# A change to a kernel

A Trainium2 kernel in Tile. Each change is traced through the code before it is run; then its result is given, and at the end why.

## The inputs

From the reference program:

~~~python
D_MODEL = 1024
BATCH = 1
SEQ = 1024
DEPTH = 2
GRID_W = 64
CTX_LEN = 256
N_MIXERS = 3
Q_BLOCK = 128
ROPE_THETA = 10000.0
LN_EPS = 1e-5
RMS_EPS = 1e-6
D_FF = 4 * D_MODEL
MLA_HEADS = 8
MLA_Q_RANK = 512
MLA_KV_RANK = 256
MLA_NOPE = 128
MLA_ROPE = 64
MLA_V = 128
NA_HEADS = 16
NA_HEAD_DIM = D_MODEL // NA_HEADS
NA_WIN_ROWS = 8
NA_WIN_COLS = 16
GQA_HEAD_DIM = 128
GQA_Q_HEADS = D_MODEL // GQA_HEAD_DIM
GQA_KV_HEADS = GQA_Q_HEADS // 4
GQA_GROUP = GQA_Q_HEADS // GQA_KV_HEADS
kernel_name = "hybrid_mla_na_gqa_dit_trunk"
_drawn_inputs = setup_inputs
def setup_inputs(seed: int = 0) -> dict:
    key = jax.random.key(seed)
    ks = iter(jax.random.split(key, 32))
    beta = (8.0 * DEPTH) ** -0.25
    n_a = len(range(0, DEPTH, N_MIXERS))
    n_b = len(range(1, DEPTH, N_MIXERS))
    n_c = len(range(2, DEPTH, N_MIXERS))
    D = D_MODEL
    def nrm(shape, s=1.0):
        return jax.random.normal(next(ks), shape, jnp.float32) * s
    def w(shape, fan_in, g=1.0):
        return nrm(shape, g * fan_in ** -0.5)
    def gain(shape):
        return 1.0 + nrm(shape, 0.05)
    return {
        "x": nrm((BATCH, SEQ, D)),
        "c": nrm((BATCH, D)),
        "ctx": nrm((BATCH, CTX_LEN, D)),
        "c_ctx": nrm((D,)),
        "ada_w": w((DEPTH, D, 6 * D), D),
        "ada_b": nrm((DEPTH, 6 * D), 0.02),
        "ln1_g": gain((DEPTH, D)),
        "ln1_b": nrm((DEPTH, D), 0.02),
        "ln2_g": gain((DEPTH, D)),
        "ln2_b": nrm((DEPTH, D), 0.02),
        "mlp_w1": w((DEPTH, D, D_FF), D),
        "mlp_w2": w((DEPTH, D_FF, D), D_FF, beta),
        "mla_w_dq": w((n_a, D, MLA_Q_RANK), D),
        "mla_q_norm": gain((n_a, MLA_Q_RANK)),
        "mla_w_uq": w((n_a, MLA_Q_RANK, MLA_HEADS * (MLA_NOPE + MLA_ROPE)), MLA_Q_RANK),
        "mla_w_dkv": w((n_a, D, MLA_KV_RANK + MLA_ROPE), D),
        "mla_kv_norm": gain((n_a, MLA_KV_RANK)),
        "mla_w_ukv": w((n_a, MLA_KV_RANK, MLA_HEADS * (MLA_NOPE + MLA_V)), MLA_KV_RANK),
        "mla_w_o": w((n_a, MLA_HEADS * MLA_V, D), MLA_HEADS * MLA_V, beta),
        "na_w_qkv": w((n_b, D, 3 * NA_HEADS * NA_HEAD_DIM), D),
        "na_b_qkv": nrm((n_b, 3 * NA_HEADS * NA_HEAD_DIM), 0.02),
        "na_rpb": nrm((n_b, NA_HEADS, 2 * NA_WIN_ROWS - 1, 2 * NA_WIN_COLS - 1), 0.1),
        "na_w_o": w((n_b, NA_HEADS * NA_HEAD_DIM, D), NA_HEADS * NA_HEAD_DIM, beta),
        "gqa_w_qkv": w((n_c, D, (GQA_Q_HEADS + 2 * GQA_KV_HEADS) * GQA_HEAD_DIM), D),
        "gqa_q_norm": gain((n_c, GQA_HEAD_DIM)),
        "gqa_k_norm": gain((n_c, GQA_HEAD_DIM)),
        "gqa_w_o": w((n_c, GQA_Q_HEADS * GQA_HEAD_DIM, D), GQA_Q_HEADS * GQA_HEAD_DIM, beta),
    }
def setup_inputs(seed=0):
    import zlib
    import numpy as np
    out = dict(_drawn_inputs(seed))
    spreads = {}
    factors = {'mla_w_dq': 2.907,
     'mla_q_norm': 8.0,
     'mla_w_uq': 2.906,
     'mla_kv_norm': 8.0,
     'na_b_qkv': 8.0,
     'na_rpb': 22.166}
    for name, (base, spread) in spreads.items():
        noise = np.random.default_rng([zlib.crc32(name.encode()), seed]).standard_normal(out[name].shape)
        drawn = base * np.exp(spread * noise) if base else spread * noise
        out[name] = __import__('jax').numpy.asarray(drawn.astype(out[name].dtype))
    for name, factor in factors.items():
        out[name] = (out[name] * factor).astype(out[name].dtype)
    return out
~~~

## The kernel

This version passes the check below. Parts that the changes do not touch are left out, as marked.

~~~python
import math
from contextlib import ExitStack
import numpy as np
import concourse.bass as bass
import concourse.tile as tile
from concourse import mybir
from concourse.masks import make_identity
F32 = mybir.dt.float32
F32R = mybir.dt.float32r
AF = mybir.ActivationFunctionType
ALU = mybir.AluOpType
AX = mybir.AxisListType.X
PSUM = bass.MemoryType.PSUM
DRAM = bass.MemoryType.DRAM
P = 128
D = 1024
KD = 8
# ... lines 18 to 20 left out
GR = [(0, 256), (256, 512), (768, 512)]
ALPHA = math.sqrt(2.0)
# ... lines 23 to 26 left out
NFF = 32
# ... lines 28 to 33 left out
class Trunk:
# ... lines 35 to 39 left out
    def f(self, ap):
        return ap.bitcast(F32)
# ... lines 42 to 44 left out
        nc.vector.tensor_tensor(lo, ps, self.f(hi), op=ALU.subtract)
    def split_sb(self, hi, lo, src, hi_eng="act", lo_eng="pool"):
        nc = self.nc
        h = nc.scalar.copy(hi, src) if hi_eng == "act" else nc.vector.tensor_copy(hi, src)
        e = nc.gpsimd if lo_eng == "pool" else nc.vector
        return h, e.tensor_tensor(lo, src, self.f(hi), op=ALU.subtract)
    def mm3(self, out, ah, al, bh, bl, first, last, more=False):
        mm = self.nc.tensor.matmul
        mm(out, lhsT=ah, rhs=bh, start=first, stop=False, skip_group_check=more)
        mm(out, lhsT=ah, rhs=bl, start=False, stop=False, skip_group_check=more)
        return mm(out, lhsT=al, rhs=bh, start=False, stop=last, skip_group_check=more)
# ... lines 56 to 64 left out
        self.dp = es.enter_context(tc.tile_pool(name="dram", bufs=1, space=DRAM))
        self.wp = es.enter_context(tc.tile_pool(name="wring", bufs=1))
# ... lines 67 to 91 left out
    def bank(self, tag, name, shape=(P, 512)):
        return self.psp.tile(list(shape), F32, tag=tag, bufs=2 if tag == "t" else 3, name=name)
    def wload(self, src, shape, nm, hi_eng="act", lo_eng="pool"):
        raw = self.wp.tile(shape, F32, tag="raw", bufs=3, name=f"raw{nm}")
        self.nc.sync.dma_start(raw, src)
        h = self.wp.tile(shape, F32R, tag="wh", bufs=2, name=f"wh{nm}")
        lo = self.wp.tile(shape, F32R, tag="wl", bufs=2, name=f"wl{nm}")
        self.split_sb(h, lo, raw, hi_eng, lo_eng)
        return h, lo
    def mods(self, pool, l, g, early=None):
        nc, a = self.nc, self.a
        box = {}
        first = (l, g) == (0, 0)
# ... lines 105 to 107 left out
        def step(k, hv=0):
            if k == 0:
                box["ps"] = self.bank("u", f"mps{l}{g}{hv}")
            ps = box["ps"]
            if first:
                if k % 2 == 0:
                    w = box["w"] = early(k // 2, hv)
                    src = a["ada_w"][l, k * P:(k + 2) * P, 0:2048].rearrange("(k p) (j c) -> p k j c", p=P, c=512)
                    for kk in range(2):
                        nc.sync.dma_start(w[:, kk], src[:, kk, hv::2, :])
                parts = [box["w"][:, k % 2, j, :] for j in range(2)]
            else:
                w = pool.tile([P, 2048], F32, tag="adaw", bufs=2, name=f"adaw{l}{g}{k}")
                nc.sync.dma_start(w, a["ada_w"][l, k * P:(k + 1) * P, g * 2048:(g + 1) * 2048])
                parts = [w[:, j * 512:(j + 1) * 512] for j in range(4)]
            for j, x in enumerate(parts):
                nc.tensor.matmul(ps[32 * j:32 * j + 32, :], lhsT=self.sT[:, k, :], rhs=x,
                                 start=(k == 0), stop=(k == KD - 1), tile_position=(0, 32 * j))
        def fin(hv=0):
# ... lines 127 to 134 left out
            nc.vector.tensor_tensor(row, box["ps"][0:n, :], bt, op=ALU.add)
            pt = self.bank("t", f"mpt{l}{g}{hv}", (P, 4, P))
# ... lines 137 to 185 left out
        e.tensor_tensor(t1, src, c2, op=ALU.mult)
# ... lines 187 to 196 left out
    def p1(self, es):
# ... lines 198 to 200 left out
        with ExitStack() as q:
            cqp = q.enter_context(tc.tile_pool(name="cqp", bufs=1, reuse_waits="tile"))
# ... lines 203 to 211 left out
            first = self.mods(ap, 0, 0, early)
# ... lines 213 to 216 left out
            with ExitStack() as s:
                wp = s.enter_context(tc.tile_pool(name="wdq", bufs=1))
# ... lines 219 to 225 left out
                for k in range(KD):
                    w = self.wp.tile([P, 832], F32, tag="raw", bufs=3, name=f"wr{k}")
                    ld = nc.sync.dma_start(w, a["wdqkv"][k])
                    h = wp.tile([P, 832], F32R, name=f"wdh{k}")
                    lo = wp.tile([P, 832], F32R, name=f"wdl{k}")
# ... lines 231 to 242 left out
                for sg in range(5):
# ... lines 244 to 250 left out
                    hh, hl = [], []
                    for k in range(KD):
# ... lines 253 to 255 left out
                        lo = wp.tile([P, 256], F32R, tag="hl", bufs=9, name=f"hl{sg}{k}")
# ... lines 257 to 259 left out
                    for tt in range(2):
# ... lines 261 to 265 left out
                        for k in range(KD):
                            wh, wl = wq[k]
                            f0, l0 = k == 0, k == KD - 1
# ... lines 269 to 272 left out
                        st = wp.tile([P, 4], F32, tag="st", bufs=3, name=f"st{t}")
# ... lines 274 to 291 left out
                        pt = self.bank("t", f"pt{t}", (P, 4, P))
# ... lines 293 to 296 left out
                        pt = self.bank("t", f"pu{t}", (P, 4, P))
# ... lines 298 to 302 left out
    def p1b(self):
# ... lines 304 to 308 left out
        with tc.tile_pool(name="p1b", bufs=1, reuse_waits="tile") as sp:
            def pe(hg):
                h, lo = self.wload(a["wuqp"][hg], [P, 4, 256], f"p{hg}")
                for g, (o, n) in enumerate(GR):
# ... lines 313 to 329 left out
                    for hh in range(4):
                        pt = self.bank("t", f"qt{hg}{g}{hh}", (P, 4, P))
# ... lines 332 to 339 left out
            def nope(pr):
                h, lo = self.wload(a["wuqn"][pr], [P, 4, 256], f"n{pr}")
# ... lines 342 to 357 left out
    def attn0(self):
        nc, tc, a = self.nc, self.tc, self.a
        self.od = [self.dp.tile([P, H0, 256], F32, name=f"od{i}") for i in range(5)]
        with ExitStack() as es:
            ap, v0, kp, qp, sp, v1 = (es.enter_context(tc.tile_pool(name=n, bufs=1, reuse_waits="tile"))
                                      for n in ("at0a", "at0v", "at0k", "at0q", "at0", "at0w"))
            def proj(pr):
                wh, wl = self.wload(a["wukv"][pr], [P, 2, 512], f"kv{pr}")
# ... lines 366 to 400 left out
            def softmax(h, t, q, kt, gks):
# ... lines 402 to 404 left out
                st = sp.tile([P, 6], F32, tag="st", bufs=8, name=f"st{h}{t}")
                p = sp.tile([P, NTOK], F32, tag="p", bufs=5, name=f"p{h}{t}")
                for i, gk in enumerate(gks):
# ... lines 408 to 410 left out
                    ph, pl = (x[:, 2, :] for x in self.ck[gk])
# ... lines 412 to 426 left out
            def pv(h, h2, pair, ps_, nb, vs):
                po = self.bank("u", f"po{h}{pair}", (P, 256))
                hs = slice(h2 * P, (h2 + 1) * P)
                for b in range(0, nb, 2):
                    pt = self.bank("t", f"pt{h}{pair}{b}", (P, 2, 2, P))
# ... lines 432 to 435 left out
                    th = sp.tile([P, 2, 256], F32R, tag="th", bufs=6, name=f"th{h}{pair}{b}")
                    tl = sp.tile([P, 2, 256], F32R, tag="tl", bufs=6, name=f"tl{h}{pair}{b}")
# ... lines 438 to 444 left out
            nxt = proj(0)
            todo = list(nxt[2])
            pend = None
            extra = [f for g in range(3) for f in self.mods(ap, 1, g)]
            for h in range(H0):
                pr, h2 = divmod(h, 2)
                if h2 == 0:
                    for f in todo:
                        f()
                    ks, vs, _, todo = nxt
                    todo = list(todo)
                    if pr + 1 < 4:
                        nxt = proj(pr + 1)
# ... lines 458 to 461 left out
                for pair in range(5):
                    pl = [softmax(h, t, qs_[grp_of(t)[0]], ks[h2], [0] if pair == 0 else [0, 1, 2])
# ... lines 464 to 476 left out
    def bcast(self, pool, src, nm, tag=None):
# ... lines 478 to 480 left out
    def normalise(self, pool, t, z, xh, halves=None, parts=1):
        nc = self.nc
        st = pool.tile([P, 2, 6], F32, tag="bn", bufs=2, name=f"bn{t}")
# ... lines 484 to 494 left out
    def to_hT(self, pool, tag, xhs, pair, hs, nm):
# ... lines 496 to 498 left out
        for k2 in range(KD // 2):
            pt = self.bank("t", f"ht{nm}{pair}{k2}", (P, 2, 256))
            for c in range(2):
                for i in range(2):
                    k = k2 * 2 + c
                    nc.tensor.transpose(pt[:, c, i * P:(i + 1) * P], xhs[i][:, k * P:(k + 1) * P], self.ident)
            for c in range(2):
                k = k2 * 2 + c
                tmp = pool.tile([P, tag[1]], F32, tag=tag[0], bufs=3, name=f"htmp{nm}{pair}{k}")[:, 0:256]
                nc.scalar.activation(tmp, pt[:, c, :], AF.Identity, scale=hs[:, 0, k:k + 1], bias=hs[:, 1, k:k + 1])
                h, lo = hT[k]
                self.split_sb(h[:, off:off + 256], lo[:, off:off + 256], tmp, hi_eng="dve", lo_eng="pool" if k % 2 else "dve")
    def to_hF(self, xhs, pair, hs, nm):
        nc = self.nc
        g, off = grp_of(pair * 2)
        if g not in self.hf:
            self.hf[g] = self.hfp.tile([P, KD, GR[g][1]], F32, name=f"hf{nm}{g}")
        for k2 in range(KD // 2):
            pt = self.bank("t", f"ht{nm}{pair}{k2}", (P, 2, 256))
            for c in range(2):
                for i in range(2):
                    k = k2 * 2 + c
                    nc.tensor.transpose(pt[:, c, i * P:(i + 1) * P], xhs[i][:, k * P:(k + 1) * P], self.ident)
            for c in range(2):
                k = k2 * 2 + c
                nc.scalar.activation(self.hf[g][:, k, off:off + 256], pt[:, c, :], AF.Identity,
                                     scale=hs[:, 0, k:k + 1], bias=hs[:, 1, k:k + 1])
    def hT_tiles(self, g, pair, nm):
        n = GR[g][1]
        key = (nm, g)
        pool = self.hp0 if g == 0 else self.hp
        if key not in self.hT:
            self.hT[key] = [tuple(pool.tile([P, n], F32R, tag=f"hT{g}_{k}_{b}", bufs=1, name=f"hT{nm}{g}{k}{b}")
                                  for b in range(2)) for k in range(KD)]
        return self.hT[key]
    def wo(self, l, w_dram, resid, hsi, nm, pools=None):
        nc, tc, a = self.nc, self.tc, self.a
        pairs = list(range(5)) if l == 0 else list(range(1, 5))
        self.x1 = {}
        with ExitStack() as es:
            def pool(n):
                return es.enter_context(tc.tile_pool(name=f"{n}{l}", bufs=1, reuse_waits="tile"))
            wp, op = pools or (pool("wow"), pool("woo"))
            sp = pool("wo")
            w = []
            def load_w(k):
                wr = self.wp.tile([P, D], F32, tag="raw", bufs=3, name=f"wor{l}{k}")
                nc.sync.dma_start(wr, w_dram[k * P:(k + 1) * P, :])
                h = wp.tile([P, D], F32R, name=f"woh{l}{k}")
                lo = wp.tile([P, D], F32R, name=f"wol{l}{k}")
                self.split_sb(h, lo, wr, lo_eng="pool" if k % 2 else "dve")
                w.append((h, lo))
            def load_o(t):
                pair, i = divmod(t, 2)
                o = self.wp.tile([P, KD, P], F32, tag="raw", bufs=3, name=f"or{l}{t}")
                nc.sync.dma_start(o, self.od[pair][:, :, i * P:(i + 1) * P])
                oh = op.tile([P, KD, P], F32R, tag="oh", bufs=2, name=f"oh{l}{t}")
                ol = op.tile([P, KD, P], F32R, tag="ol", bufs=2, name=f"ol{l}{t}")
                self.split_sb(oh, ol, o, lo_eng="dve")
                return oh, ol
            gates, os_ = {}, {}
# ... lines 560 to 563 left out
            if l == 1:
                lg = self.bcast(sp, a["ln2_g"][0], "wolg")
                lb = self.bcast(sp, a["ln2_b"][0], "wolb")
            def load_x(t):
                x = sp.tile([P, D], F32, tag="xr", bufs=4, name=f"xr{l}{t}")
                nc.sync.dma_start(x, resid(t))
                if l == 1:
                    nc.gpsimd.tensor_tensor(x, x, lg, op=ALU.mult)
                    nc.vector.tensor_tensor(x, x, lb, op=ALU.add)
                return x
            def mm(t, o, pys, k):
                for n in range(2):
                    ns = slice(n * 512, (n + 1) * 512)
                    self.mm3(pys[n], o[0][:, k, :], o[1][:, k, :], w[k][0][:, ns], w[k][1][:, ns],
                             k == 0, k == KD - 1)
            def banks(t):
                return [self.bank("ud"[n], f"py{l}{t}{n}") for n in range(2)]
            for pair in pairs:
                v = 1 if pair == 0 else 0
                if v not in gates:
                    gates[v] = self.bcast(sp, self.grow[l][0][v], f"g1{l}{v}", "gate")
                xhs = []
                for i in range(2):
# ... lines 587 to 636 stand in the diff
            split("S2")
# ... lines 638 to 752 stand in the diff
        pairs = list(range(5)) if l == 0 else list(range(1, 5))
        with ExitStack() as es:
            def pool(n, st=es, **kw):
                return st.enter_context(tc.tile_pool(name=f"{n}{l}", bufs=1, reuse_waits="tile", **kw))
            up, yp, ep = pool("du"), pool("dy"), pool("de")
            top = ExitStack()
            rp, xp = pool("dr", top), pool("dx", top)
            y = {t: yp.tile([P, D], F32, name=f"y{l}{t}") for p in pairs for t in (2 * p, 2 * p + 1)}
            gates, aff = {}, []
            def gate(v):
                if v not in gates:
                    gates[v] = self.bcast(ep, self.grow[l][1][v], f"g2{l}{v}", f"row{v}")
                return gates[v]
            def weights(bi, fs):
                ws = []
                for i, f in enumerate(fs):
                    wr = self.wp.tile([P, D], F32, tag="raw", bufs=3, name=f"w2r{l}{f}")
# ... lines 770 to 776 stand in the diff
                    ws.append((h, lo))
                return ws
            def residual(t):
                if not aff:
                    for n in ("ln1_g", "ln1_b"):
                        x = self.bcast(rp, a[n][l], f"{n}{l}", f"row{len(aff)}")
                        nc.vector.tensor_scalar(x, x, ALPHA, None, op0=ALU.mult)
                        aff.append(x)
                x = ep.tile([P, D], F32, tag="xr", bufs=2, name=f"xa{l}{t}")
                nc.sync.dma_start(x, self.x1[t])
                nc.gpsimd.tensor_tensor(x, x, aff[0], op=ALU.mult)
                nc.gpsimd.tensor_tensor(x, x, aff[1], op=ALU.add)
                self.x1[t] = self.dp.tile([P, D], F32, name=f"x1e{l}{t}")
                nc.scalar.dma_start(self.x1[t], x)
            def prep(t, v):
                x = ep.tile([P, D], F32, tag="xr", bufs=2, name=f"xq{l}{t}")
                nc.sync.dma_start(x, self.x1[t])
                nc.gpsimd.tensor_tensor(y[t], y[t], gate(v), op=ALU.mult)
                nc.vector.tensor_tensor(y[t], y[t], x, op=ALU.add)
            fin = []
            def emit(t):
                if not fin:
                    fin.append(self.bcast(ep, a["ln2_g"][l], f"ln2g{l}", "row1"))
                    fin.append(self.bcast(ep, a["ln2_b"][l], f"ln2b{l}", "row2"))
                cut = 640 if t == 7 else 512
                parts = [(nc.vector, slice(0, cut)), (nc.vector if t == 9 else nc.gpsimd, slice(cut, D))]
                for e, sl in parts:
                    e.tensor_tensor(y[t][:, sl], y[t][:, sl], fin[0][:, sl], op=ALU.mult)
                    e.tensor_tensor(y[t][:, sl], y[t][:, sl], fin[1][:, sl], op=ALU.add)
                    if t == 9:
                        nc.scalar.dma_start(self.out[(t - 2) * P:(t - 1) * P, sl], y[t][:, sl])
                if t < 9:
                    nc.scalar.dma_start(self.out[(t - 2) * P:(t - 1) * P, :], y[t])
            def load(bi, fs, p):
                g, off = grp_of(2 * p)
                u = up.tile([P, 4, 2, 256], F32R, tag="ub", bufs=3, name=f"ub{l}{bi}{p}")
                for i, f in enumerate(fs):
                    nc.sync.dma_start(self.f(u[:, i]), self.ud[f][g][:, :, off:off + 256])
                return u
            def products(bi, t, i, u, w2, n):
                ns = slice(n * 512, (n + 1) * 512)
                sl = slice(i * P, (i + 1) * P)
                py = self.bank("ud"[n], f"py{l}{bi}{t}{n}")
                for c, (wh, wl) in enumerate(w2):
                    self.mm3(py, u[:, c, 0, sl], u[:, c, 1, sl], wh[:, ns], wl[:, ns], c == 0, c == len(w2) - 1)
                return py, ns
            order = sorted(y)
            f = 0
            blocks = []
# ... lines 826 to 831 stand in the diff
                if final:
                    top.close()
                    if hpools:
                        hpools()
# ... lines 836 to 842 stand in the diff
                            pys = [products(bi, t, i, u, w2, n) for n in range(2)]
                            def half(n, t=t, pys=pys):
                                py, ns = pys[n]
                                if l == 1:
                                    nc.vector.tensor_tensor(y[t][:, ns], py, y[t][:, ns], op=ALU.add)
                                    return
                                ty = ep.tile([P, 512], F32, tag="r", bufs=2, name=f"ty{l}{t}{n}")
                                nc.vector.tensor_tensor(ty, py, gates[v][:, ns], op=ALU.mult)
                                nc.gpsimd.tensor_tensor(y[t][:, ns], y[t][:, ns], ty, op=ALU.add)
                            self.normalise(ep, f"{l}m{t}", y[t], y[t], half, 2 if l == 1 and t == 9 else 1)
                            if l == 1:
                                emit(t)
                                continue
                            if t >= 2:
                                self.x2[t] = self.dp.tile([P, D], F32, name=f"x2d{t}")
                                nc.scalar.dma_start(self.x2[t], y[t])
                            if i == 1:
                                self.to_hT(ep, ("htmp", 256), [y[t - 1], y[t]], p, self.hs[1][v], nm2)
                            continue
                        for n in range(2):
                            py, ns = products(bi, t, i, u, w2, n)
                            if bi == 0:
                                nc.scalar.copy(y[t][:, ns], py)
                            else:
                                nc.vector.tensor_tensor(y[t][:, ns], py, y[t][:, ns], op=ALU.add)
                        if bi == len(blocks) - 2:
                            prep(t, v)
                    if nw is None and not final:
                        nw = weights(bi + 1, blocks[bi + 1])
                    if 1 <= bi < len(blocks) - 2 and order:
                        residual(order.pop(0))
                w2 = nw
    def attn1(self, nm, last):
        nc, tc, a = self.nc, self.tc, self.a
        self.od = [None] + [self.dp.tile([P, KD, 256], F32, name=f"oe{i}") for i in range(1, 5)]
        hf = (slice(0, 64), slice(64, 128))
        with ExitStack() as es:
            qp, kp, vp, sp = (es.enter_context(tc.tile_pool(name=n, bufs=1, reuse_waits="tile"))
                              for n in ("at1q", "at1k", "at1v", "at1"))
            def project(p):
                ws, qS = {}, {}
                kS = kp.tile([P, 2, NTOK], F32R, tag="kS", bufs=2, name=f"kS{p}")
                vS = vp.tile([P, 10, 2, P], F32R, tag="vS", bufs=2, name=f"vS{p}")
                def mm(s, g):
                    n = GR[g][1]
                    if s not in ws:
                        ws[s] = self.wload(a["nqkv"][s, p], [P, KD, P], f"n{p}{s}")
                    pj = self.bank("u", f"nj{p}{s}{g}")
                    hT = self.hT[(nm, g)]
                    wh, wl = ws[s]
                    for k in range(KD):
                        if k in (2, 4, 6):
                            yield
                        self.mm3(pj[:, 0:n], wh[:, k, :], wl[:, k, :], hT[k][0], hT[k][1], k == 0, k == KD - 1)
                    tmp = sp.tile([P, 512], F32, tag="jt", bufs=2, name=f"njt{p}{s}{g}")
# ... lines 898 to 904 left out
                def query(g):
                    x = yield from mm(0, g)
                    q = qp.tile([P, 2, 2, 512], F32R, tag="qS", bufs=3, name=f"qS{p}{g}")
                    for b in range(2):
                        d, e = hf[b], hf[1 - b]
                        nc.vector.tensor_copy(q[d, b, 0, :], x[d, :])
                        nc.gpsimd.tensor_tensor(q[d, b, 1, :], x[d, :], self.f(q[d, b, 0, :]), op=ALU.subtract)
                        nc.scalar.copy(q[e, b, 1, :], self.f(q[d, b, 0, :]))
                        nc.vector.tensor_copy(q[e, b, 0, :], self.f(q[d, b, 1, :]))
                    qS[g] = q
                def key(g):
                    o, n = GR[g]
                    x = yield from mm(1, g)
                    for b in range(2):
                        d, e = hf[b], hf[1 - b]
                        nc.vector.tensor_copy(kS[d, b, o:o + n], x[d, :])
                        nc.gpsimd.tensor_tensor(kS[e, b, o:o + n], x[d, :], self.f(kS[d, b, o:o + n]),
                                                op=ALU.subtract)
                def val(g):
                    o, n = GR[g]
                    x = yield from mm(2, g)
                    pt = self.bank("t", f"nvt{p}{g}", (P, 4, P))
                    m = n // P
                    for i in range(m):
                        nc.tensor.transpose(pt[:, i, :], x[:, i * P:(i + 1) * P], self.ident)
                    src = pt[:, 0:m, :].rearrange("p t (h d) -> p t h d", h=2)
# ... lines 931 to 956 left out
                st = sp.tile([P, 6], F32, tag="st", bufs=8, name=f"nst{p}{b}{j}")
# ... lines 958 to 981 left out
            def fill():
                def step():
                    while todo and next(todo[0], 0) == 0:
                        todo.pop(0)
                self.after(step, self.mark)
            def transposes(p, half, b, pi, pps):
                nm_ = f"{p}{half}{b}"
                if pi == 0:
                    acc["tc"] = [sp.tile([P, 2, 512], F32R, tag=f"tc{x}", bufs=1, name=f"tc{nm_}{x}")
                                 for x in range(2)]
                    acc["tl"] = [sp.tile([P, 12, P], F32R, tag=f"tl{x}", bufs=1, name=f"tl{nm_}{x}")
                                 for x in range(2)]
                tc_, tl_ = acc["tc"], acc["tl"]
                pt = self.bank("t", f"npt{nm_}{pi}", (P, 2, 2, P))
# ... lines 996 to 999 left out
                csl = slice(pi * 256, (pi + 1) * 256)
                self.split_ps(tc_[0][:, :, csl], tc_[1][:, :, csl], pt.rearrange("p c i q -> p c (i q)"))
                for i in range(2):
# ... lines 1003 to 1005 left out
                    pt = self.bank("t", f"nqt{nm_}{j}", (P, 4, P))
                    for c in range(nk):
                        self.mark = nc.tensor.transpose(pt[:, c, :], pps[i][:, 256 + c * P:256 + (c + 1) * P],
# ... lines 1009 to 1012 left out
                    self.split_ps(d[0], d[1], pt[:, 0:nk, :])
            def values(p, half, b, cur, ot):
                qS, kS, vS = cur
                nm_ = f"{p}{half}{b}"
                tc_, tl_ = acc["tc"], acc["tl"]
                po = self.bank("u", f"npo{nm_}")
# ... lines 1019 to 1031 left out
                d, e = hf[b], hf[1 - b]
                to = sp.tile([P, 512], F32, tag="jt", bufs=2, name=f"nto{nm_}")
                nc.scalar.copy(to[d, :], po[e, :])
                nc.vector.tensor_tensor(ot[d, :], po[d, :], to[d, :], op=ALU.add)
# ... lines 1036 to 1038 left out
            def drain():
                for _ in todo.pop(0):
                    pass
            cur, early, late = project(0)
            todo = [early]
            drain()
            ots = {}
            def finish(p, half, b, pi, pps, cur, late):
                transposes(p, half, b, pi, pps)
                if pi == 1:
                    if half == 0 and b == 0 and todo and todo[0] is late:
                        drain()
                    if b == 0:
                        ots[half] = sp.tile([P, 512], F32, tag="ot", bufs=1, name=f"not{p}{half}")
                    values(p, half, b, cur, ots[half])
            pend = None
            for p in range(8):
                if p:
                    if todo:
                        drain()
                    cur, late = nxt, nlate
                todo.append(late)
                if p < 7:
                    nxt, early, nlate = project(p + 1)
                    todo.append(early)
                gms = [load_bias(p, b) for b in range(2)]
                for half in range(2):
                    for b in range(2):
                        for pi in range(2):
                            if half == 1 and b == 0 and pi == 0 and p == 7:
                                last()
                            pps = scores(p, half, b, pi, cur, gms[b])
                            fill()
                            if pend is not None:
                                finish(*pend, late)
                            pend = (p, half, b, pi, pps, cur)
            finish(*pend, late)
    def run(self, es):
        a, tc = self.a, self.tc
        self.setup(es)
        with ExitStack() as s:
            self.p1(s)
            self.attn0()
        def pool(st, name, **kw):
            return st.enter_context(tc.tile_pool(name=name, bufs=1, reuse_waits="tile", **kw))
        self.hT = {}
        h, w = ExitStack(), ExitStack()
        def hpools():
# ... lines 1087 to 1109 stand in the diff
    d = {}
    idx = np.arange(NLAT)
    col8, r, c = idx // 128, (idx % 128) // 8, idx % 8
    perm = r * 64 + col8 * 8 + c
    tok = np.concatenate([f("ctx")[0], f("x")[0][perm]], 0)
    d["xtok"] = tok.reshape(10, P, D)
    d["xT"] = tok.reshape(5, 256, KD, P).transpose(0, 3, 2, 1)
    d["cvec"] = np.stack([f("c")[0], f("c_ctx")], 0).reshape(2, KD, P).transpose(2, 1, 0)
    d["ada_w"] = f("ada_w")
    d["adab0"] = np.repeat(f("ada_b")[0, :2048].reshape(2, 2, 512), 32, axis=0)
    d["adab"] = np.repeat(f("ada_b").reshape(2, 3, 4, 512), 32, axis=2)
    ln = np.stack([np.stack([f(n + "_g"), f(n + "_b")], 1) for n in ("ln1", "ln2")], 1)
    d["lncols"] = ln.reshape(4, 2, KD, P)[[0, 1, 2, 3]].transpose(3, 0, 1, 2)
    for n in ("ln1_g", "ln1_b", "ln2_g", "ln2_b"):
        d[n] = f(n)
    d["bqkv"] = f("na_b_qkv")[0].reshape(24, P).T
    half = np.arange(16, dtype=np.float32)
    freqs = (np.float32(10000.0) ** (-half / np.float32(16))).astype(np.float32)
    ang = np.stack([(perm // 64).astype(np.float32)[:, None] * freqs,
                    (perm % 64).astype(np.float32)[:, None] * freqs], 1)
    cos, sin = np.cos(ang).astype(np.float32), np.sin(ang).astype(np.float32)
# ... lines 1131 to 1142 left out
    d["w1"] = f("mlp_w1").reshape(2, KD, P, NFF, P).transpose(0, 3, 2, 1, 4)
# ... lines 1144 to 1162 left out
def kernel(**inputs):
# ... lines 1164 to 1169 left out
    out = nc.dram_tensor("out_0", (NLAT, D), F32, kind="ExternalOutput").ap()
    with _tile.TileContext(nc, schedule_with_timeline_sim=True) as tc, ExitStack() as es:
        Trunk(tc, aps, out).run(es)
# ... lines 1173 to 1176 left out
    return got[back].reshape(1, NLAT, D)
~~~

## The check

Each version is built for the chip and then run in the instruction-level simulator with its race detector on. The run must end, and the outputs must be finite and agree with the reference within bounds. A version can fail by a data race, a semaphore race, a deadlock, NaN or inf, wrong values, a read of memory that it has not written, or a refusal by the build. The simulator fills memory that was never written with NaN and refuses most reads of bytes that still belong to an earlier tile. Tile gives a tile its slot at its first write; tiles of one tag take their slots in the order in which the code first writes them, while other ready work may be reordered; a deadlock over slots is found when the kernel is built.

## Change 1, to the kernel above

~~~diff
--- before.py
+++ after.py
@@ -587,50 +587,147 @@
                     t = pair * 2 + i
                     x = load_x(t)
                     o = os_.pop(t) if t in os_ else load_o(t)
+                    if t == 9:
+                        next(self.upg)
                     pys = banks(t)
                     for k in range(KD):
                         mm(t, o, pys, k)
-                    ty = sp.tile([P, D], F32, tag="ty", bufs=1, name=f"ty{l}{t}")
                     for n in range(2):
                         ns = slice(n * 512, (n + 1) * 512)
-                        nc.vector.tensor_tensor(ty[:, ns], pys[n], gates[v][:, ns], op=ALU.mult)
-                    nc.vector.scalar_tensor_tensor(x, x, ALPHA, ty, op0=ALU.mult, op1=ALU.add)
+                        ty = sp.tile([P, 512], F32, tag="ty", bufs=1, name=f"ty{l}{t}{n}")
+                        nc.vector.tensor_tensor(ty, pys[n], gates[v][:, ns], op=ALU.mult)
+                        nc.vector.scalar_tensor_tensor(x[:, ns], x[:, ns], ALPHA, ty, op0=ALU.mult, op1=ALU.add)
                     self.normalise(sp, f"{l}a{t}", x, x)
                     xhs.append(x)
                     self.x1[t] = self.dp.tile([P, D], F32, name=f"x1d{l}{t}")
                     nc.scalar.dma_start(self.x1[t], x)
                 self.to_hF(xhs, pair, self.hs[hsi][v], nm)
-    def mlp(self, l, nm, nm2, front, hpools=None):
-        self.ud = [[self.dp.tile([P, 2, n], F32, name=f"ud{l}_{f}_{g}") for g, (o, n) in enumerate(GR)]
-                   for f in range(NFF)]
-        self.up(l, nm, front)
-        self.down(l, nm, nm2, hpools)
-    def up(self, l, nm, front):
+                if pair == 2:
+                    next(self.upg)
+    def mlp(self, l, first, nm2, hpools=None):
+        for _ in self.upg:
+            pass
+        first.close()
+        self.down(l, nm2, hpools)
+    def up(self, l, pool, front):
         nc, tc, a = self.nc, self.tc, self.a
+        A, B, T, raws = {}, {}, {}, {}
+        NP = NFF // 2
+        blk = {}
+        def blocks(g, names):
+            for i, n in enumerate(names):
+                blk[n] = self.hf[g][:, i % 2 * 4:i % 2 * 4 + 4]
+        def opnd(p, n, tags=None):
+            A[n] = [p.tile([P, 4, 512], F32R, tag=f"{t}{l}", bufs=1, name=f"{n}{b}{l}")
+                    for b, t in zip("hl", tags or (n + "h", n + "l"))]
+        def split(n):
+            for j in range(0, 4, 2):
+                self.split_sb(A[n][0][:, j:j + 2], A[n][1][:, j:j + 2], blk[n][:, j:j + 2], lo_eng="dve")
+        def comb(o, x, y, op):
+            for j in range(0, 4, 2):
+                nc.vector.tensor_tensor(blk[o][:, j:j + 2], blk[x][:, j:j + 2], blk[y][:, j:j + 2], op=op)
+        def load(fp, i):
+            f = 2 * fp + i
+            r = self.wp.tile([P, KD, P], F32, tag="raw", bufs=3, name=f"w1r{l}{f}")
+            nc.sync.dma_start(r, a["w1"][l, f])
+            raws[fp, i] = r
+        def pair(ring, fp, n):
+            p, tags = (self.wp, ("wh", "wl")) if ring == "w" else (self.ws, ("th", "tl"))
+            return [p.tile([P, KD, P], F32R, tag=t, bufs=2, name=f"{t}{l}{fp}{n}") for t in tags]
+        def halves(fp, names, h, lo):
+            for i, n in enumerate(names):
+                B[fp, n] = (h[:, 4 * i:4 * i + 4], lo[:, 4 * i:4 * i + 4])
+        def X(fp, ring="w"):
+            h, lo = pair(ring, fp, "x")
+            self.split_sb(h, lo, raws[fp, 0])
+            halves(fp, ("11", "21"), h, lo)
+        def Y(fp):
+            h, lo = pair("w", fp, "y")
+            s = slice(0, 8) if l == 0 or fp == 0 else slice(4, 8)
+            self.split_sb(h[:, s], lo[:, s], raws[fp, 1][:, s])
+            halves(fp, ("12", "22"), h, lo)
+        def Ta(fp):
+            t = tp.tile([P, KD, P], F32, tag="ta", bufs=1, name=f"ta{l}{fp}")
+            r0, r1 = raws[fp, 0], raws[fp, 1]
+            nc.vector.tensor_tensor(t[:, 0:4], r1[:, 0:4], r0[:, 0:4], op=ALU.subtract)
+            nc.vector.tensor_tensor(t[:, 4:8], r1[:, 4:8], t[:, 0:4], op=ALU.subtract)
+            T[fp] = t[:, 4:8]
+            h, lo = pair("s", fp, "a")
+            self.split_sb(h, lo, t)
+            halves(fp, ("T1", "T2"), h, lo)
+        def Tb(fp):
+            t = tp.tile([P, KD, P], F32, tag="tb", bufs=1, name=f"tb{l}{fp}")
+            r0, r1 = raws[fp, 0], raws[fp, 1]
+            nc.vector.tensor_tensor(t[:, 0:4], r1[:, 4:8], r1[:, 0:4], op=ALU.subtract)
+            nc.vector.tensor_tensor(t[:, 4:8], r0[:, 4:8], T[fp], op=ALU.subtract)
+            h, lo = pair("s", fp, "b")
+            self.split_sb(h, lo, t)
+            halves(fp, ("T3", "T4"), h, lo)
+        def prod(ps, w, x, first, last):
+            for k in range(4):
+                self.mm3(ps, w[0][:, k, :], w[1][:, k, :], x[0][:, k, :], x[1][:, k, :],
+                         first and k == 0, k == 3, not first)
+        def put(u, f, g):
+            nc.scalar.copy(u[:, 0], self.f(u[:, 1]))
+            nc.vector.tensor_tensor(u[:, 1], self.f(u[:, 1]), self.f(u[:, 0]), op=ALU.subtract)
+            nc.scalar.dma_start(self.ud[f][g], self.f(u))
+        def out_tile(n, nm_):
+            return ep.tile([P, 2, 512], F32R, tag="uhl", bufs=6, name=f"uhl{nm_}")[:, :, 0:n]
+        def from_ps(ps, f, g, u):
+            r = self.f(u[:, 1])
+            nc.scalar.activation(r, ps, AF.Relu)
+            nc.vector.scalar_tensor_tensor(r, ps, 0.0, r, op0=ALU.max, op1=ALU.mult)
+            put(u, f, g)
+        def from_sb(ps, x, f, g, nm_):
+            u = out_tile(512, nm_)
+            r = self.f(u[:, 1])
+            nc.vector.tensor_tensor(r, ps, x, op=ALU.add)
+            nc.scalar.activation(r, r, AF.Relu)
+            nc.scalar.activation(r, r, AF.Square)
+            put(u, f, g)
+        blocks(1, ("A11", "A12", "S2", "S4"))
+        for n in ("A11", "A12"):
+            opnd(pool, n)
+            split(n)
+        yield
+        load(0, 0)
+        load(0, 1)
+        X(0)
+        Y(0)
+        yield
         with ExitStack() as es:
-            def pool(n, st=es, **kw):
-                return st.enter_context(tc.tile_pool(name=f"{n}{l}", bufs=1, reuse_waits="tile", **kw))
-            ap = pool("ma", side="right")
-            A = {}
-            for n in ("A11", "S2", "S1", "S3", "A12", "A22", "S4"):
-                A[n] = [ap.tile([P, 4, 512], F32R, name=f"{n}{b}{l}") for b in "hl"]
+            ap = es.enter_context(tc.tile_pool(name=f"ma{l}", bufs=1, reuse_waits="tile", side="right"))
+            px = ap.tile([P, 512], F32, name=f"p1x{l}")
+            names = ("A21", "A22", "S2", "S1", "S3")
             if l == 0:
-                hc = [ap.tile([P, KD, 256], F32R, name=f"hc{b}") for b in "hl"]
-            x0, x1 = self.hf[1], self.hf[2]
-            blk = {"A11": x0[:, 0:4], "A12": x0[:, 4:8], "A21": x1[:, 0:4], "A22": x1[:, 4:8], "S3": x1[:, 0:4],
-                   "S1": x1[:, 4:8], "S2": x0[:, 0:4], "S4": x0[:, 4:8]}
-            def split(n):
-                for j in range(0, 4, 2):
-                    self.split_sb(A[n][0][:, j:j + 2], A[n][1][:, j:j + 2], blk[n][:, j:j + 2], lo_eng="dve")
-            def comb(o, x, y, op):
-                for j in range(0, 4, 2):
-                    nc.vector.tensor_tensor(blk[o][:, j:j + 2], blk[x][:, j:j + 2], blk[y][:, j:j + 2], op=op)
-            split("A11")
-            split("A12")
-            if l == 0:
-                for j in range(0, 8, 4):
-                    self.split_sb(hc[0][:, j:j + 4], hc[1][:, j:j + 4], self.hf[0][:, j:j + 4], lo_eng="dve")
+                ev = [ap.tile([P, 4, 512], F32R, tag=f"ev{i}", bufs=1, name=f"ev{l}{i}") for i in range(2)]
+                for n in names:
+                    opnd(ap, n)
+            else:
+                opnd(ap, "S3")
+                for n in names[:4]:
+                    opnd(ap, n)
+                ev = [ap.tile([P, 4, 512], F32R, tag=f"ev{i}", bufs=1, name=f"ev{l}{i}") for i in range(2)]
+            ev = [e[:, 2 * i:2 * i + 2] for e in ev for i in range(2)]
+            blocks(2, ("A21", "A22", "S3", "S1"))
+            split("A21")
             split("A22")
+            load(1, 0)
+            X(1, "s")
+            load(1, 1)
+            def plain(q, f, g, w, x, u):
+                for i in range(2):
+                    prod(q, B[0, w[i]], A[x[i]], i == 0, i == 1)
+                from_ps(q, f, g, u)
+            plain(self.bank("u", f"pl{l}0"), 0, 1, ("11", "21"), ("A11", "A12"), ev[0])
+            plain(self.bank("d", f"pl{l}1"), 1, 1, ("12", "22"), ("A11", "A12"), ev[1])
+            pa = self.bank("u", f"pl{l}2")
+            prod(pa, B[1, "11"], A["A11"], True, False)
+            nc.scalar.copy(px, pa)
+            prod(pa, B[1, "21"], A["A12"], False, True)
+            from_ps(pa, 2, 1, ev[2])
+            plain(self.bank("d", f"pl{l}3"), 0, 2, ("11", "21"), ("A21", "A22"), ev[3])
+            plain(self.bank("u", f"pl{l}4"), 1, 2, ("12", "22"), ("A21", "A22"), ev[0])
             comb("S1", "A21", "A22", ALU.add)
             comb("S3", "A11", "A21", ALU.subtract)
             comb("S2", "S1", "A11", ALU.subtract)
@@ -638,115 +735,74 @@
             split("S1")
             split("S3")
             comb("S4", "A12", "S2", ALU.subtract)
+            opnd(ap, "S4", ("A21h", "A21l"))
             split("S4")
+            if l == 0:
+                hc = [ap.tile([P, KD, 256], F32R, tag=f"ev{i}", bufs=1, name=f"hc{i}") for i in range(2)]
+                for j in range(0, 8, 4):
+                    self.split_sb(hc[0][:, j:j + 4], hc[1][:, j:j + 4], self.hf[0][:, j:j + 4], lo_eng="dve")
             front.close()
-            tp, ep = pool("mT"), pool("me")
-            def prepare(fp):
+            tp, ep = (es.enter_context(tc.tile_pool(name=f"{n}{l}", bufs=1, reuse_waits="tile")) for n in ("mT", "me"))
+            pts = {}
+            def ctx(fp, n, w0, w1):
+                if l:
+                    return
+                f = 2 * fp + n
+                if f not in pts:
+                    pts[2 * fp], pts[2 * fp + 1] = (lambda b: (b[:, 0], b[:, 1]))(self.bank("t", f"st{fp}", (P, 2, 256)))
+                for k in range(KD):
+                    w = B[fp, w0 if k < 4 else w1]
+                    self.mm3(pts[f], w[0][:, k % 4, :], w[1][:, k % 4, :], hc[0][:, k, :], hc[1][:, k, :],
+                             k == 0, k == KD - 1)
+                from_ps(pts[f], f, 0, out_tile(256, f"x{fp}{n}"))
+            Ta(1)
+            for fp in range(1, NP):
                 f0, f1 = 2 * fp, 2 * fp + 1
-                raw = []
-                for f in (f0, f1):
-                    r = self.wp.tile([P, KD, P], F32, tag="raw", bufs=3, name=f"w1r{l}{f}")
-                    nc.sync.dma_start(r, a["w1"][l, f])
-                    raw.append(r)
-                B = {}
-                b11, b21, b12, b22 = raw[0][:, 0:4], raw[0][:, 4:8], raw[1][:, 0:4], raw[1][:, 4:8]
-                T = {}
-                def pair(p, tags, n):
-                    return [p.tile([P, KD, P], F32R, tag=t, bufs=2, name=f"{t}{l}{fp}{n}") for t in tags]
-                def X():
-                    h, lo = pair(self.wp, ("wh", "wl"), "x")
-                    self.split_sb(h, lo, raw[0])
-                    B["11"], B["21"] = (h[:, 0:4], lo[:, 0:4]), (h[:, 4:8], lo[:, 4:8])
-                def Y():
-                    h, lo = pair(self.wp, ("wh", "wl"), "y")
-                    s = slice(0, 8) if l == 0 else slice(4, 8)
-                    self.split_sb(h[:, s], lo[:, s], raw[1][:, s])
-                    B["12"], B["22"] = (h[:, 0:4], lo[:, 0:4]), (h[:, 4:8], lo[:, 4:8])
-                def Ta():
-                    t = tp.tile([P, KD, P], F32, tag="ta", bufs=1, name=f"ta{l}{fp}")
-                    nc.vector.tensor_tensor(t[:, 0:4], b12, b11, op=ALU.subtract)
-                    nc.vector.tensor_tensor(t[:, 4:8], b22, t[:, 0:4], op=ALU.subtract)
-                    T["2"] = t[:, 4:8]
-                    h, lo = pair(self.ws, ("th", "tl"), "a")
-                    self.split_sb(h, lo, t)
-                    B["T1"], B["T2"] = (h[:, 0:4], lo[:, 0:4]), (h[:, 4:8], lo[:, 4:8])
-                def Tb():
-                    t = tp.tile([P, KD, P], F32, tag="tb", bufs=1, name=f"tb{l}{fp}")
-                    nc.vector.tensor_tensor(t[:, 0:4], b22, b12, op=ALU.subtract)
-                    nc.vector.tensor_tensor(t[:, 4:8], b21, T["2"], op=ALU.subtract)
-                    h, lo = pair(self.ws, ("th", "tl"), "b")
-                    self.split_sb(h, lo, t)
-                    B["T3"], B["T4"] = (h[:, 0:4], lo[:, 0:4]), (h[:, 4:8], lo[:, 4:8])
-                return B, [Ta, X, Tb, Y]
-            def prod(ps, w, x, first, last):
-                for k in range(4):
-                    self.mm3(ps, w[0][:, k, :], w[1][:, k, :], x[0][:, k, :], x[1][:, k, :],
-                             first and k == 0, k == 3, not first)
-            def put(src, f, g, n, nm_):
-                uhl = ep.tile([P, 2, 512], F32R, tag="uhl", bufs=4, name=f"uhl{nm_}")
-                nc.scalar.copy(uhl[:, 0, 0:n], src)
-                nc.vector.tensor_tensor(uhl[:, 1, 0:n], src, self.f(uhl[:, 0, 0:n]), op=ALU.subtract)
-                nc.scalar.dma_start(self.ud[f][g], self.f(uhl[:, :, 0:n]))
-            def from_ps(ps, f, g, n, nm_):
-                r = ep.tile([P, 512], F32, tag="c", bufs=4, name=f"r{nm_}")[:, 0:n]
-                nc.scalar.activation(r, ps, AF.Relu)
-                nc.vector.scalar_tensor_tensor(r, ps, 0.0, r, op0=ALU.max, op1=ALU.mult)
-                put(r, f, g, n, nm_)
-            def from_sb(ps, x, f, g, nm_):
-                c = ep.tile([P, 512], F32, tag="c", bufs=4, name=f"c{nm_}")
-                nc.vector.tensor_tensor(c, ps, x, op=ALU.add)
-                nc.scalar.activation(c, c, AF.Relu)
-                nc.scalar.activation(c, c, AF.Square)
-                put(c, f, g, 512, nm_)
-            B, todo = prepare(0)
-            for i in (1, 0, 2, 3):
-                todo[i]()
-            for fp in range(NFF // 2):
-                f0, f1 = 2 * fp, 2 * fp + 1
-                nxt, todo = prepare(fp + 1) if fp + 1 < NFF // 2 else (None, [lambda: None] * 4)
+                todo = []
+                if fp + 1 < NP:
+                    for i in range(2):
+                        load(fp + 1, i)
+                    todo = [lambda f=f: f(fp + 1) for f in (Ta, X, Tb, Y)]
+                def step():
+                    if todo:
+                        todo.pop(0)()
                 pa, pb, pc = (self.bank("ud"[fp % 2], f"s{x}{l}{fp}") for x in "abc")
                 def sb(n):
                     return ep.tile([P, 512], F32, tag=n, bufs=1, name=f"{n}{l}{fp}")
-                def ctx(n, w0, w1):
-                    if l:
-                        return
-                    for k in range(KD):
-                        w = B[w0] if k < 4 else B[w1]
-                        self.mm3(pt[:, n, :], w[0][:, k % 4, :], w[1][:, k % 4, :], hc[0][:, k, :], hc[1][:, k, :],
-                                 k == 0, k == KD - 1)
-                    from_ps(pt[:, n, :], 2 * fp + n, 0, 256, f"x{fp}{n}")
-                if l == 0:
-                    pt = self.bank("t", f"st{fp}", (P, 2, 256))
-                prod(pa, B["11"], A["A11"], True, False)
-                p1 = sb("p1")
-                nc.scalar.copy(p1, pa)
-                if fp == 0:
-                    prod(pa, B["21"], A["A12"], False, True)
-                    from_ps(pa, f0, 1, 512, f"a{l}{fp}")
-                    ctx(0, "11", "21")
-                prod(pb, B["T2"], A["S2"], True, False)
+                p1 = px
+                if fp > 1:
+                    prod(pa, B[fp, "11"], A["A11"], True, False)
+                    p1 = sb("p1")
+                    nc.scalar.copy(p1, pa)
+                prod(pb, B[fp, "T2"], A["S2"], True, False)
                 u2 = sb("u2")
                 nc.vector.tensor_tensor(u2, pb, p1, op=ALU.add)
-                prod(pc, B["T1"], A["S1"], True, False)
-                todo[0]()
-                prod(pb, B["T3"], A["S3"], False, False)
+                prod(pc, B[fp, "T1"], A["S1"], True, False)
+                if fp == 1:
+                    if l == 0:
+                        ctx(1, 0, "11", "21")
+                        for n in range(2):
+                            ctx(0, n, ("11", "12")[n], ("21", "22")[n])
+                    Tb(1)
+                    Y(1)
+                step()
+                prod(pb, B[fp, "T3"], A["S3"], False, False)
                 u3 = sb("u3")
                 nc.vector.tensor_tensor(u3, pb, p1, op=ALU.add)
                 from_sb(pc, u3, f1, 2, f"d{l}{fp}")
-                if fp:
-                    prod(pa, B["21"], A["A12"], False, True)
-                    from_ps(pa, f0, 1, 512, f"a{l}{fp}")
-                    ctx(0, "11", "21")
-                todo[1]()
-                prod(pb, B["T4"], A["A22"], False, True)
+                if fp > 1:
+                    prod(pa, B[fp, "21"], A["A12"], False, True)
+                    from_ps(pa, f0, 1, out_tile(512, f"a{l}{fp}"))
+                    ctx(fp, 0, "11", "21")
+                step()
+                prod(pb, B[fp, "T4"], A["A22"], False, True)
                 from_sb(pb, p1, f0, 2, f"c{l}{fp}")
-                todo[2]()
-                prod(pc, B["22"], A["S4"], False, True)
+                step()
+                prod(pc, B[fp, "22"], A["S4"], False, True)
                 from_sb(pc, u2, f1, 1, f"b{l}{fp}")
-                ctx(1, "12", "22")
-                todo[3]()
-                B = nxt
-    def down(self, l, nm, nm2, hpools):
+                ctx(fp, 1, "12", "22")
+                step()
+    def down(self, l, nm2, hpools):
         nc, tc, a = self.nc, self.tc, self.a
         self.x2 = {}
         sizes = [2, 4, 4, 4, 4, 4, 4, 2, 4]
@@ -770,7 +826,7 @@
                     nc.sync.dma_start(wr, a["mlp_w2"][l, f * P:(f + 1) * P, :])
                     if l == 1 and bi == len(sizes) - 1:
                         nc.gpsimd.tensor_tensor(wr, wr, gate(0), op=ALU.mult)
-                    p, tags, n = (xp, ("xh", "xl"), 4) if bi % 2 else ((self.wp, ("wh", "wl"), 2) if i < 2 else
+                    p, tags, n = (xp, ("xh", "xl"), 4) if bi % 2 else ((self.wp, ("wh", "wl"), 2) if i % 2 else
                                                                       (self.ws, ("th", "tl"), 2))
                     h, lo = (p.tile([P, D], F32R, tag=t, bufs=n, name=f"w2{t}{l}{f}") for t in tags)
                     self.split_sb(h, lo, wr)
@@ -826,6 +882,7 @@
             for n in sizes:
                 blocks.append(list(range(f, f + n)))
                 f += n
+            us = {p: load(0, blocks[0], p) for p in pairs[:3]}
             w2 = weights(0, blocks[0])
             for bi, fs in enumerate(blocks):
                 final = bi == len(blocks) - 1
@@ -836,7 +893,7 @@
                 nw = None
                 for p in pairs:
                     v = 1 if p == 0 else 0
-                    u = load(bi, fs, p)
+                    u = us.pop(p) if p in us else load(bi, fs, p)
                     for i in range(2):
                         t = 2 * p + i
                         if final:
@@ -1087,23 +1144,27 @@
             self.hp = pool(h, "hT", side="right")
             self.hp0 = pool(h, "hT0", side="right")
         def front(l):
-            st, f = ExitStack(), ExitStack()
+            self.ud = [[self.dp.tile([P, 2, n], F32, name=f"ud{l}_{f}_{g}") for g, (o, n) in enumerate(GR)]
+                       for f in range(NFF)]
+            st, m, f = ExitStack(), ExitStack(), ExitStack()
             self.ws = pool(st, f"ws{l}")
+            first = pool(m, f"mA{l}")
             self.hfp, self.hf = pool(f, f"hf{l}"), {}
-            return st, f
-        st, f = front(0)
+            self.upg = self.up(l, first, f)
+            return st, m
+        st, m = front(0)
         self.wo(0, a["w_o0"], lambda t: a["xtok"][t], 0, "m0")
-        self.mlp(0, "m0", "a1", f, hpools)
+        self.mlp(0, m, "a1", hpools)
         st.close()
         box = []
         def last():
             h.close()
             box.extend(pool(w, n, side="right") for n in ("wow1", "woo1"))
         self.attn1("a1", last)
-        st, f = front(1)
+        st, m = front(1)
         self.wo(1, a["w_o1"], lambda t: self.x2[t], 2, "m1", box)
         w.close()
-        self.mlp(1, "m1", None, f)
+        self.mlp(1, m, None)
         st.close()
 def layout(i):
     f = lambda n: np.asarray(i[n])
~~~

### Trace

1. The diff, hunk by hunk.
 - `wo`: `next(self.upg)` at `t == 9` and after pair 2; `ty` becomes [P,512], `bufs=1`.
 - `up` becomes a generator. A11 and A12 move to pool `mA`. `X(0)` and `Y(0)` use tags raw, wh, wl. Results are formed inside the `uhl` or `ev` tile through `self.f`.
 - Five plain products use PSUM tags u and d; new tiles are `px`, `ev0`, `ev1`, A21. S4 takes the A21 tags and `hc` the ev tags.
 - The loop starts at `fp = 1`; `ctx` uses `pts` on tag t; `uhl` gets 6 slots and tag c goes.
 - `down`: the ring is chosen by `i % 2`; three `ub` loads precede `weights(0)`.
 - `run`: `self.ud`, `mA` and the generator are created in `front`.

2. Generator points. Is `hf[1]` complete at the first `next`? `GR[1] = (256, 512)` covers pairs 1 and 2, and the call follows `to_hF` of pair 2, in both layers. The second `next` runs the loads, `X(0)` and `Y(0)`. `mlp` drains the rest after pair 4 has filled `hf[2]`. `tp` is first used by `Ta(1)` and `ep` by `sb("u2")`, after their creation; the plain products pass `ev` tiles instead.

3. Block names. `i % 2 * 4` gives A11, S2 = `hf[1][:, 0:4]`; A12, S4 = `[4:8]`; A21, S3 = `hf[2][:, 0:4]`; A22, S1 = `[4:8]`. This equals the removed `blk`. A11, A12, A21 and A22 are split before the in-place `comb` calls overwrite those blocks.

4. Values. Group 1 of f = 0 is B11·A11 + B21·A12 and of f = 1 is B12·A11 + B22·A12; group 2 uses A21 and A22 likewise. Is B12 written for layer 1? `l == 0 or fp == 0` splits all eight chunks at fp = 0. For fp ≥ 1 only `ctx` reads "12", and it returns when `l` is 1. For fp = 1, `pa` gives `px` = P1, then P1 + P2 for f = 2, group 1. The loop skips both under `if fp > 1` and sets `p1 = px`. It supplies (3,2), (2,2), (3,1). Group 0 comes from `ctx(1,0)`, `ctx(0,0)`, `ctx(0,1)`, `ctx(1,1)`. Every `ud[f][g]` that `down` reads has one writer.

5. Tag raw, 3 slots. The order is r00, r01, r10, r11, r20, r21. r11 needs r00, read only by `X(0)`. r20 needs r01, freed by `Y(0)`. r21 needs r10, last read by the subtraction in `Tb(1)`. That subtraction needs `T[1]` and the fresh tile `tb`, neither of which depends on r21. No cycle forms. At fp = 8, r90 and r91 take the slots of r71 and r80 on the same pattern. At fp = 15 nothing is loaded and `todo` is empty.

6. Tags th/tl, 2 slots: `X(1,"s")`, `Ta(1)`, `Tb(1)`, `Ta(2)`, `Tb(2)`. `Tb(1)` needs one of the two slots, held by `X(1)` and `Ta(1)`, whose last readers, `ctx(1, 0, "11", "21")` and the T1 product, are written before it. `Ta(2)` needs the other one; the T2 and T1 products and `ctx(1, 0, "11", "21")` precede `step()`. `Tb(2)` follows the T4 product. Tags wh/wl run `X(0)`, `Y(0)`, `Y(1)`, `X(2)`, `Y(2)`. `Y(1)` follows `ctx(0,0)`, `X(2)` follows `ctx(0,1)`, and `Y(2)` follows `ctx(1,1)`. Each slot's readers come first in the code.

7. PSUM. The plain products take u, d, u, d, u, each evacuated by `from_ps`. At fp = 1 the tag-d tile `pa` is declared and never written, so it takes no slot; `pb` and `pc` need two of three. How the builder treats an untouched tile is not printed. On tag t, `st1` lives to the end of fp = 1 beside `st0`, which is two slots; `st2` takes the slot `st0` freed. Does `start=True` on half 1 hurt half 0? The Trainium skill, "PSUM — Partial Sum Buffer", states that the flag clears bits and leaves data, and half 0 has finished accumulating. The copy into `px` is a tracked read between two products, and the second product has `first` false, so it adds.

8. In-tile results. `from_ps` writes `self.f(u[:, 1])`, `put` copies it into `u[:, 0]` as F32R and subtracts in place over exactly the same elements. Each vector instruction has at most one PSUM input. The DMA reads both halves over `0:n`, all written. `ev[0]` is used twice; the second Relu write overlaps the earlier DMA read inside one tile, which Tile orders. `hc` is [P,8,256], 8 KiB like `ev`, and waits for those DMAs. S4 resolves to tags `A21h{l}` and `A21l{l}` and waits only for the last plain product.

9. Pool nesting. On the left: ws, mA, hf, then the `wo` pools; `front.close()` drops hf, mT and me open and close, then `first.close()`. On the right, `w.close()` precedes the opening of `ma1`. The order is last-in, first-out.

10. `down`. Sizes 2 and 4 put at most two tiles on each of wh and th. The three early loads fill the three `ub` slots and read `ud[0]`, `ud[1]` only. The fourth load is written after `weights(0)` and the products of the first pair.

11. SBUF per partition, in KiB. During `wo(0)`: wring 28, ws 16, mA 32, hf 40, wow 64, woo 16, xr 16, gate 4, ty 2, total 218 = 223,232 bytes. During `wo(1)`, hf is 32 and `lg`, `lb` add 8: again 218. In `up(0)`: 28 + 16 + 32 + 40 + ma (2 + 16 + 80) = 214. The Trainium skill, "SBUF — State Buffer", gives 224 KiB active and about 208 after the descriptor scratch. The passing version held 28 + 16 + 40 + 128 = 212 KiB = 217,088 bytes, above 212,992. So 208 does not bound sums formed this way. Against 229,376 bytes, 6,144 remain for the `setup` tiles and the `normalise` statistics. The `setup` and `bcast` lines are left out, so the total cannot be closed.

12. Weighing. No slot cycle, unwritten read or wrong product appears in steps 2 to 10. The open risk is a refusal for space: the largest of the sums in step 11 rises from 212 to 218 KiB, which stays under the active size but rests on unseen tiles and an unseen limit. The unwritten `pa` is a smaller unknown. The riskiest new access is `Tb(1)` taking the th slot of `X(1,"s")`, closed by `ctx(1, 0, "11", "21")` standing before it. The forecast is a pass, with a build refusal the likeliest alternative.

Verdict before the run: it passes the check (chance of passing: 62 in 100).

### Result

The version passed the check.

## Why change 1 passed

A near version produced NaN or inf:

~~~text
NonfiniteError: ud0_2_0_8226 has 65536 nan elements, 100%
~~~

From that version to this one:

~~~diff
--- before.py
+++ after.py
@@ -744,19 +744,17 @@
             front.close()
             tp, ep = (es.enter_context(tc.tile_pool(name=f"{n}{l}", bufs=1, reuse_waits="tile")) for n in ("mT", "me"))
+            pts = {}
             def ctx(fp, n, w0, w1):
                 if l:
                     return
                 f = 2 * fp + n
+                if f not in pts:
+                    pts[2 * fp], pts[2 * fp + 1] = (lambda b: (b[:, 0], b[:, 1]))(self.bank("t", f"st{fp}", (P, 2, 256)))
                 for k in range(KD):
                     w = B[fp, w0 if k < 4 else w1]
-                    self.mm3(pt[:, n, :], w[0][:, k % 4, :], w[1][:, k % 4, :], hc[0][:, k, :], hc[1][:, k, :],
+                    self.mm3(pts[f], w[0][:, k % 4, :], w[1][:, k % 4, :], hc[0][:, k, :], hc[1][:, k, :],
                              k == 0, k == KD - 1)
-                from_ps(pt[:, n, :], f, 0, out_tile(256, f"x{fp}{n}"))
-            if l == 0:
-                pt = self.bank("t", "st0", (P, 2, 256))
-                ctx(0, 0, "11", "21")
-                ctx(0, 1, "12", "22")
-            for f in (Ta, Tb, Y):
-                f(1)
+                from_ps(pts[f], f, 0, out_tile(256, f"x{fp}{n}"))
+            Ta(1)
             for fp in range(1, NP):
                 f0, f1 = 2 * fp, 2 * fp + 1
@@ -772,6 +770,4 @@
                 def sb(n):
                     return ep.tile([P, 512], F32, tag=n, bufs=1, name=f"{n}{l}{fp}")
-                if l == 0:
-                    pt = self.bank("t", f"st{fp}", (P, 2, 256))
                 p1 = px
                 if fp > 1:
@@ -783,4 +779,11 @@
                 nc.vector.tensor_tensor(u2, pb, p1, op=ALU.add)
                 prod(pc, B[fp, "T1"], A["S1"], True, False)
+                if fp == 1:
+                    if l == 0:
+                        ctx(1, 0, "11", "21")
+                        for n in range(2):
+                            ctx(0, n, ("11", "12")[n], ("21", "22")[n])
+                    Tb(1)
+                    Y(1)
                 step()
                 prod(pb, B[fp, "T3"], A["S3"], False, False)
~~~

The weakest place is the coverage of `self.ud[f][g]` after work was peeled out of the loop. In the loop, `ctx(fp, 0, "11", "21")` stands under `if fp > 1`, so it is skipped at `fp = 1`. The peeled product before the loop covers only group 1 of f = 2, through `from_ps(pa, 2, 1, ev[2])`. Group 0 of f = 2 therefore has one writer, the added `ctx(1, 0, "11", "21")` under `if fp == 1`.

The near version lacks that call: before its loop it runs only `ctx(0, 0, ...)` and `ctx(0, 1, ...)`. The message names `ud0_2_0`, which is layer 0, f = 2, group 0. Its shape `[P, 2, 256]` holds 128 × 2 × 256 = 65536 elements, all NaN because unwritten memory is filled so. The reader is likely `load` in `down`, block [2, 3, 4, 5], pair 0.

The rule comes from the code: each `ud[f][g]` that `down` loads needs a writer in `up`. The call reads the weights of `X(1, "s")` on the two-slot th/tl tags, so `Tb(1)` moved behind it; the opposite order was not run, and nothing shown says that it would fail, since the matmuls of that call do not depend on `Tb(1)`.

On a chip. No chip run of this version is shown, and a pass in the simulator leaves that open.

The trace in hindsight. The forecast was right. Step 4 decided it by listing `ctx(1,0)` among the writers of group 0. Step 12 cited that line only as closing the th slot; the near run shows it as the sole writer of `ud0_2_0`. The sums 218 KiB = 223,232 bytes, 214 and 212 recount. The result settles two doubts: the build accepts the unwritten `pa` at `fp = 1` (step 7), and the SBUF total fits (step 11). Step 11 rested on left-out `setup` and `bcast` lines, its 4 KiB for the gate included; step 2 rested on the unprinted `grp_of`.

To carry over. When part of a loop trip is peeled out and the rest is guarded by a condition such as `if fp > 1`, list every output index that the guarded block wrote for that trip, per layer, and find its new writer. Then check that the new writer does not wait on any tile that needs the slot of the weights it reads.
